# A change to a kernel

A Trainium2 kernel in raw Bass. Each change is traced through the code before it is run; then its result is given, and at the end why.

## The inputs

From the reference program:

~~~python
D_MODEL = 1024
BATCH = 1
SEQ = 256
DEPTH = 2
RET_HEADS = 8
RET_DK = 64
RET_DV = D_MODEL // RET_HEADS
RET_CHUNK = 128
RET_ROPE_BASE = 10000.0
ATT_HD = 64
ATT_HEADS = D_MODEL // ATT_HD
ATT_KV_HEADS = 4
WINDOW = 128
ATT_BLOCK = 128
ROPE_DIMS = ATT_HD // 4
ROPE_THETA = 500000.0
PEER_HEADS = 8
PEER_NKEYS = 128
PEER_EXPERTS = PEER_NKEYS * PEER_NKEYS
PEER_QDIM = 256
PEER_TOPK = 16
PEER_CHUNK = 128
EPS = 1e-6
NEG_INF = -1e30
kernel_name = "hybrid_retention_swa_peer_adaln"
_drawn_inputs = setup_inputs
def setup_inputs(seed: int = 0) -> dict:
    key = jax.random.key(seed)
    ks = jax.random.split(key, 18)
    D = D_MODEL
    in_w = 2 * RET_HEADS * RET_DK + 2 * RET_HEADS * RET_DV + ATT_HEADS * ATT_HD + 2 * ATT_KV_HEADS * ATT_HD + 2 * D
    nrm = jax.random.normal
    x = nrm(ks[0], (BATCH, SEQ, D), jnp.float32)
    c = nrm(ks[1], (BATCH, D), jnp.float32)
    positions = (jnp.arange(SEQ, dtype=jnp.int32)[None, :]
                 + jax.random.randint(ks[2], (BATCH, 1), 0, 1024, dtype=jnp.int32))
    ada_w = nrm(ks[3], (DEPTH, D, 6 * D), jnp.float32) * (0.2 * D ** -0.5)
    ada_b = nrm(ks[4], (DEPTH, 6 * D), jnp.float32) * 0.1
    norm1_g = 1.0 + 0.05 * nrm(ks[5], (DEPTH, D), jnp.float32)
    norm2_g = 1.0 + 0.05 * nrm(ks[6], (DEPTH, D), jnp.float32)
    w_in = nrm(ks[7], (DEPTH, D, in_w), jnp.float32) * D ** -0.5
    ret_gn_g = 1.0 + 0.05 * nrm(ks[8], (DEPTH, RET_HEADS * RET_DV), jnp.float32)
    sinks = 0.5 * nrm(ks[9], (DEPTH, ATT_HEADS), jnp.float32)
    w_out = nrm(ks[10], (DEPTH, D, D), jnp.float32) * D ** -0.5
    peer_wq = nrm(ks[11], (DEPTH, D, PEER_HEADS * PEER_QDIM), jnp.float32) * D ** -0.5
    peer_k1 = nrm(ks[12], (DEPTH, PEER_HEADS, PEER_NKEYS, PEER_QDIM // 2), jnp.float32) * (PEER_QDIM // 2) ** -0.5
    peer_k2 = nrm(ks[13], (DEPTH, PEER_HEADS, PEER_NKEYS, PEER_QDIM // 2), jnp.float32) * (PEER_QDIM // 2) ** -0.5
    peer_u = nrm(ks[14], (DEPTH, PEER_EXPERTS, D), jnp.float32) * D ** -0.5
    peer_v = nrm(ks[15], (DEPTH, PEER_EXPERTS, D), jnp.float32) * PEER_HEADS ** -0.5
    final_g = 1.0 + 0.05 * nrm(ks[16], (D,), jnp.float32)
    return {"x": x, "c": c, "positions": positions, "ada_w": ada_w, "ada_b": ada_b,
            "norm1_g": norm1_g, "norm2_g": norm2_g, "w_in": w_in, "ret_gn_g": ret_gn_g,
            "sinks": sinks, "w_out": w_out, "peer_wq": peer_wq, "peer_k1": peer_k1,
            "peer_k2": peer_k2, "peer_u": peer_u, "peer_v": peer_v, "final_g": final_g}
def setup_inputs(seed=0):
    import zlib
    import numpy as np
    out = dict(_drawn_inputs(seed))
    spreads = {}
    factors = {'norm1_g': 5.647, 'norm2_g': 5.557, 'ret_gn_g': 8.0, 'sinks': 32.762}
    for name, (base, spread) in spreads.items():
        noise = np.random.default_rng([zlib.crc32(name.encode()), seed]).standard_normal(out[name].shape)
        drawn = base * np.exp(spread * noise) if base else spread * noise
        out[name] = __import__('jax').numpy.asarray(drawn.astype(out[name].dtype))
    for name, factor in factors.items():
        out[name] = (out[name] * factor).astype(out[name].dtype)
    return out
~~~

## The kernel

This version passes the check below. Parts that the changes do not touch are left out, as marked.

~~~python
from contextlib import ExitStack
import concourse.bass as bass
import concourse.mybir as mybir
import numpy as np
F32 = mybir.dt.float32
F32R = mybir.dt.float32r
F16 = mybir.dt.float16
I32 = mybir.dt.int32
U32 = mybir.dt.uint32
ALU = mybir.AluOpType
ACT = mybir.ActivationFunctionType
AX_X = mybir.AxisListType.X
ds = bass.ds
P = 128
D = 1024
SEQ = 256
DEPTH = 2
EPS = 1e-6
KC = D // P
TB = SEQ // P
RH, RDK, RDV = 8, 64, 128
AH, AKV, AHD = 16, 4, 64
ATT_SCALE = AHD ** -0.5
RSTD_FACTOR = -0.5 / D
LOW_AT = 4
PH, NKEYS, TOPK = 8, 128, 16
UNITS = TB * PH
REMOVED = -3.0e38
C_RQ, C_RK, C_RV, C_AQ, C_AK, C_AV, C_GB, C_GA, C_RG = 0, 4, 8, 16, 24, 26, 28, 36, 44
V_HALF = 512
N_WIN = 52
N_ROT = 9
GA_RAW = 41
N_WOUT, N_WQ, N_U, N_V = KC, 2 * PH, NKEYS, NKEYS
B_WIN = 0
B_WOUT = B_WIN + N_WIN
B_WQ = B_WOUT + N_WOUT
B_U = B_WQ + N_WQ
B_V = B_U + N_U
N_TOKEN = C_AQ - C_RV + C_GB - C_AV
E_WIN = N_WIN - N_TOKEN
E_WQ, E_U, E_ALL = E_WIN, E_WIN + N_WQ, E_WIN + N_WQ + N_U
N_BLOCKS = B_V + N_V
RING = 4
LONG = 16
N_MOD = 6 * KC
SH1, SC1, G1, SH2, SC2, G2 = range(0, N_MOD, KC)
MOD_FIRST = 2 * KC
MOD_GROUP = 4
# ... lines 50 to 55 left out
SWAPS = 4
BATCH = 8
# ... lines 58 to 63 stand in the diff
W_PT0 = W_DS
W_HF = W_DS + RH * DW
# ... lines 66 to 80 left out
UNIT_BLOCKS = 5
Q_FIRST = 7
N_EARLY = N_WQ - Q_FIRST
N_U1 = UNIT_BLOCKS * UNITS - N_EARLY
TURN_AT = N_U1 + 2
G_FIRST = N_U1 + 5
# ... lines 87 to 91 left out
def evicted(m):
    if m >= B_WQ:
        return E_WQ + m - B_WQ
    return m - (C_AQ - C_RV) * (m >= C_AQ) - (C_GB - C_AV) * (m >= C_GB)
def score_heads(j):
    h = 8 * (j // 4) + 4 * (j % 2) + 2 * (j // 2 % 2)
    return h, h + 1
# ... lines 99 to 109 stand in the diff
V_C = V_SINK + DEPTH * AH
V_ALL = V_C + KC
# ... lines 112 to 120 left out
class Steps:
    def __init__(self, eng, sem):
        self.eng, self.sem, self.n, self.shift = eng, sem, 0, 0
    def done(self, ins):
        ins.then_inc(self.sem, 1)
        self.n += 1
        return self.n + self.shift
    def wait(self, value=None):
        self.eng.wait_ge(self.sem, self.n + self.shift if value is None else value)
    def link(self, ins):
        self.done(ins)
        self.wait()
    def loop(self, count, per, body, first=0):
        start = self.n
        with self.eng.Fori(first, count) as i:
            self.shift = (i - first) * per if per else 0
# ... lines 137 to 143 stand in the diff
            return ctx.enter_context(nc.sbuf_tensor(name, shape, dt))
        def sem(name):
            return ctx.enter_context(nc.semaphore(name))
        big = sb("big", [P, NKEYS * SEQ])
        xT = sb("xT", [P, KC, SEQ])
        h_both = sb("h_both", [P, 2, KC, SEQ], F32R)
        h_hi, h_lo = h_both[:, 0], h_both[:, 1]
        raw = sb("raw", [P, RING, D])
        w_hi = sb("w_hi", [P, 2, D], F32R)
        w_lo = sb("w_lo", [P, 2, D], F32R)
        p_hi = sb("p_hi", [P, 2, SEQ], F32R)
        p_lo = sb("p_lo", [P, 2, SEQ], F32R)
        cond = sb("cond", [P, D])
        hot1 = sb("hot1", [P, 2, BATCH, NKEYS])
        hot2 = sb("hot2", [P, 2, BATCH, NKEYS])
        mod_ring1 = hot2[:].rearrange("p s b n -> p s (b n)")
        con = sb("con", [P, K_ALL])
        vec = sb("vec", [P, V_ALL])
        mod = sb("mod", [P, DEPTH, N_MOD])
# ... lines 163 to 167 left out
        acted = sb("acted", [P, 2, SEQ])
        iota16 = sb("iota16", [P, NKEYS], F16)
# ... lines 170 to 179 stand in the diff
            if len(shape) == 1:
                return ap
            names = " ".join("abcd"[:len(shape)])
            return ap.rearrange(f"p ({names}) -> p {names}", **dict(zip("abcd", shape)))
# ... lines 184 to 201 left out
        res = hot1[:].rearrange("p s b n -> p (s b n)")[:, 0:3 * UNITS * TOPK].rearrange(
            "p (a u k) -> p a u k", a=3, u=UNITS)
        hot1h = hot1[:].rearrange("p s b n -> p (s b n)").bitcast(F16)[:, 0:2 * BATCH * NKEYS].rearrange(
            "p (s b n) -> p s b n", s=2, b=BATCH)
        hot2h = hot2[:].rearrange("p s b n -> p (s b n)").bitcast(F16).rearrange(
# ... lines 207 to 212 stand in the diff
        sig = words(W_S1, D)
        turned_at = words(W_S1 + D, 2, SEQ)
        raw_in = [sem(f"raw_in{s}") for s in range(RING)]
        hi_ready, lo_ready, block_done, out_taken = map(sem, ("hi_ready", "lo_ready", "block_done", "out_taken"))
        small_in, vec_in, x_in, c_in, pos_in = map(sem, ("small_in", "vec_in", "x_in", "c_in", "pos_in"))
        act_step, vec_step, unit_step = map(sem, ("act_step", "vec_step", "unit_step"))
        sig_c, cond_ready, angles, trig_made, trig_out, trig_in = map(sem, (
# ... lines 220 to 224 left out
        mod_used = sem("mod_used")
# ... lines 226 to 239 left out
        att_masked = sem("att_masked")
        merged, mhi_ready, mlo_ready = map(sem, ("merged", "mhi_ready", "mlo_ready"))
        score_ready, score_copied = map(sem, ("score_ready", "score_copied"))
        shifted, exped, gates_ready, choice_turned, choices_ready = map(sem, (
            "shifted", "exped", "gates_ready", "choice_turned", "choices_ready"))
        hot1_ready, hot2_pool, hot2_act, hot2_dve, gate_mat, gate_used = map(sem, (
            "hot1_ready", "hot2_pool", "hot2_act", "hot2_dve", "gate_mat", "gate_used"))
# ... lines 247 to 252 stand in the diff
        E, M, Y = (0, 1), (2, 3), (4, 5, 6, 7)
        block = ctx.enter_context(nc.Block())
        @block.sync
        def _(sp):
            def load(src, i, j, base, l):
                n = base + RING * i + j
                ge(sp, lo_ready, n - RING + 1)
                sp.dma_start(raw[:, j, :], src(l, RING * i + j)).then_inc(raw_in[j], 16)
# ... lines 261 to 300 left out
            for l in range(DEPTH):
                base = l * N_BLOCKS
                for q, (count, src) in enumerate(srcs):
# ... lines 304 to 327 left out
                    if q == 1:
# ... lines 329 to 331 left out
                        first = N_WOUT // RING
                    if q == 4 and l + 1 < DEPTH:
                        def both(i):
                            for j in range(RING):
                                load(src, i, j, base, l)
                                if j % 2:
# ... lines 338 to 350 stand in the diff
                                load(src, i, j, base, l)
                    if q == 1:
                        sp.wait_ge(att_out, TB * (l + 1))
                        sp.dma_start(words(W_KT, 2 * PH * NKEYS), keys[l]).then_inc(keys_in, 16)
                    base += count
            for k in range(0, KC, 2):
                sp.wait_ge(result, k + 2)
                sp.dma_start(out[:, k:k + 2, :], hf[:, k:k + 2, :]).then_inc(stored, 16)
            sp.wait_ge(stored, 16 * (KC // 2))
        @block.gpsimd
        def _(pool):
            for l in range(DEPTH):
                pool.wait_ge(choices_ready, 2 * (l + 1))
                pool.wait_ge(gates_ready, l + 1)
                def hot(i, first=False):
# ... lines 366 to 379 stand in the diff
            def round_hi(n, j):
                act.wait_ge(raw_in[j], (n - j) * (16 // RING) + 16)
                ge(act, block_done, n - 1)
                nc.scalar.copy(w_hi[:, j % 2, :], raw[:, j, :]).then_inc(hi_ready, 1)
            def take(n, dst, func, j):
                act.wait_ge(block_done, n + 1)
# ... lines 386 to 420 left out
            for l in range(DEPTH):
# ... lines 422 to 553 left out
                def fill(g):
                    lo, hi = M_PROD + 4 * g, min(M_PROD + 4 * g + 4, N_U)
                    nc.scalar.copy(acts[:, lo:hi, :].rearrange("p m (h t) -> p (m h) t", h=2),
# ... lines 557 to 563 stand in the diff
                        nc.scalar.activation(o, iota, ACT.Square, bias=rt[:, 1, col:col + 1], scale=-1.0).then_inc(act_step, 1)
                        st.n += 1
                    st.wait()
                    for t in range(ACT_TOK):
                        o = hot2[:, b % 2, POOL_TOK + t, :]
                        col = b * BATCH + POOL_TOK + t
                        last = nc.scalar.activation(o, o, ACT.Relu, bias=rt[:, 2, col:col + 1],
# ... lines 571 to 604 stand in the diff
                        if m == FILL_AT[0]:
                            act.wait_ge(score_used, l + 1)
                        fill(early + FILL_AT.index(m))
                    if m == N_U1 - 1:
                        act.wait_ge(shifted, l + 1)
                        nc.scalar.activation(res[:, 2, :, :], res[:, 2, :, :], ACT.Exp).then_inc(exped, 1)
                def outputs(i, end=False):
                    for j in range(RING):
                        m = RING * i + j
                        n = l * N_BLOCKS + B_V + m
                        if not (end and j >= 2):
                            act.wait_ge(block_done, n + 1)
                            round_p(m + 2, j % 2)
# ... lines 618 to 627 stand in the diff
                        act.wait_ge(block_done, (l + 1) * N_BLOCKS)
                    nc.scalar.activation(words(W_PJ, 4, 512)[:, g, :], bank(Y[2 * (g % 2) + g // 2]), ACT.Copy,
                                         scale=1.0 / GATE_SCALE).then_inc(y_copied, 1)
# ... lines 631 to 633 left out
        def _(dve):
            st = Steps(dve, vec_step)
# ... lines 636 to 730 left out
            for l in range(DEPTH):
# ... lines 732 to 896 left out
                def unit(at, j):
# ... lines 898 to 925 left out
                    if j == 4:
                        us.wait()
                        us.done(tt(pick, splf.unsqueeze(3).broadcast_to([P, 2, TOPK, TOPK]),
                                   iota[:, 0:TOPK].unsqueeze(1).unsqueeze(1).broadcast_to([P, 2, TOPK, TOPK]), ALU.is_equal))
                        us.wait()
# ... lines 931 to 936 stand in the diff
                        unit((m - Q_FIRST) // UNIT_BLOCKS, (m - Q_FIRST) % UNIT_BLOCKS)
                n0 = l * N_BLOCKS + B_U
                gt = res[:, 2, :, :]
# ... lines 940 to 946 stand in the diff
                       iota16[:].unsqueeze(1).broadcast_to([P, BATCH, P]), ALU.is_equal).then_inc(hot1_ready, 1)
# ... lines 948 to 951 left out
                    last.then_inc(hot2_dve, 1)
                def weigh(b, products):
                    if b == 0:
# ... lines 955 to 962 stand in the diff
                    g8 = ps[:, 2 + 2 * (b % 2):4 + 2 * (b % 2), :].rearrange("p h (t i) -> p i h t", t=BATCH // 2)
                    tt(a8, a8, g8, ALU.mult).then_inc(gate_used, 1)
# ... lines 965 to 976 stand in the diff
                    if m < N_U1:
                        unit((m + N_EARLY) // UNIT_BLOCKS, (m + N_EARLY) % UNIT_BLOCKS)
                    if m == N_U1 - 4:
                        us.wait()
                        nc.vector.tensor_copy(sums[:, 0:1], sums[:, 0:1]).then_inc(score_used, 1)
                    if m == N_U1 - 1:
                        us.wait()
                        us.link(tt(shift_w, gt, gt[:, :, 0:1].broadcast_to([P, UNITS, TOPK]), ALU.subtract))
                        nc.vector.tensor_copy(gt, shift_w).then_inc(shifted, 1)
                    if m == N_U1:
                        dve.wait_ge(exped, l + 1)
# ... lines 988 to 993 stand in the diff
                        us.done(nc.vector.tensor_copy(row16[:], bank(M[0])[:, SEQ:2 * SEQ]))
                        nc.vector.tensor_copy(rt[:, 1, :], bank(M[0])[:, 0:SEQ]).then_inc(choices_ready, 1)
                        us.link(ts(gate16[:, 1, :], turned_gate, GATE_SCALE, None, ALU.mult))
                        us.link(stt(gate16[:, 0, :], turned_gate, GATE_SCALE, gate16[:, 1, :], ALU.mult, ALU.subtract))
                        ts(neg[:], rt[:, 2, :].rearrange("p (b t) -> p b t", t=BATCH)[:, :, POOL_TOK:POOL_TOK + ACT_TOK], -2.0, None,
                           ALU.mult).then_inc(choices_ready, 1)
# ... lines 1000 to 1012 stand in the diff
                n0 = l * N_BLOCKS + B_V
                def outputs(i, ada_on=False, end=False):
                    for j in range(RING):
                        if not (end and j == RING - 1):
                            low_p(RING * i + j + 1, (j + 1) % 2)
                        if not (end and j == RING - 1 and l == DEPTH - 1):
# ... lines 1019 to 1039 stand in the diff
                scale(k).then_inc(result, 1)
# ... lines 1041 to 1062 stand in the diff
                if g == PE_GROUP:
                    pe.wait_ge(cond_t_ready, 1)
# ... lines 1065 to 1070 left out
            def project_pair(q, n, e):
# ... lines 1072 to 1091 left out
                with_lo(0, KC - 1).then_inc(block_done, 1)
# ... lines 1093 to 1095 left out
                with_lo(1, KC - 1).then_inc(block_done, 1)
            def stage(l, base, first, count):
# ... lines 1098 to 1104 stand in the diff
                    with pe.Fori(0, count // LONG) as i:
                        body(i, first + ahead, LONG)
            def square_sum(q, k):
                pe.wait_ge(sq_ready, KC * q + k + 1)
                last = mm(bank(E[1])[:, 0:SEQ], ones, sq[:, k, :], start=(k == 0), stop=(k == KC - 1))
                if k == KC - 1:
                    last.then_inc(ssq_ready, 1)
# ... lines 1112 to 1116 left out
            for l in range(DEPTH):
# ... lines 1118 to 1122 left out
                    def part(t, c, w, h):
                        return mm(o[t], h[:, 2 * q + c, P * t:P * (t + 1)], w[:, s, V_HALF * c:V_HALF * (c + 1)],
                                  start=(q == 0 and c == 0 and w is w_hi and h is h_hi),
                                  stop=(q == 3 and c == 1 and w is w_lo))
# ... lines 1127 to 1141 left out
                    def part(t, c, w, h):
                        return mm(bank(M[1])[:, SEQ * t:SEQ * (t + 1)], h[:, 4 * r + c, P * t:P * (t + 1)],
                                  w[:, s, SEQ * c:SEQ * (c + 1)],
                                  start=(r == 0 and c == 0 and t == 0 and w is w_hi and h is h_hi),
                                  stop=(r == 1 and c == 3 and w is w_lo), skip_group_check=True)
# ... lines 1147 to 1263 left out
                    def part(m, which):
                        w = (w_hi, w_hi, w_lo)[which][:, s, P * m:P * (m + 1)]
                        hi, lo = (h_hi[:, k, :], h_lo[:, k, :]) if k >= 2 else (p_hi[:, k, :], p_lo[:, k, :])
                        return mm(bank(4 + m // 2)[:, SEQ * (m % 2):SEQ * (m % 2 + 1)], w, (hi, lo, hi)[which],
                                  start=begin and which == 0 and m % 2 == 0, stop=close and which == 2,
                                  skip_group_check=True)
# ... lines 1270 to 1301 left out
                for m in range(2, N_WQ):
                    project(l * N_BLOCKS + B_WQ + m, l * EV + E_WQ + m, m % RING)
# ... lines 1304 to 1319 stand in the diff
                            k = BATCH // 2 * h + t
                            for c in (1, 0):
# ... lines 1322 to 1345 stand in the diff
                        n = l * N_BLOCKS + B_V + m
                        s = j % 2
                        pe.wait_ge(hi_ready, n + 1)
                        pe.wait_ge(phi_ready, l * N_V + m + 1)
                        for which in range(3):
                            if which == 1:
# ... lines 1352 to 1369 stand in the diff
                            last = part(1, t, f, which, False, which == 2)
                        if f and t:
# ... lines 1372 to 1378 stand in the diff
                        if k >= 2:
                            pe.wait_ge(x_ready, KC * (q - 1) + k - 1)
                        for t in range(TB):
                            src = words(W_PJ, 4, 512)[:, 2 * (k // 4) + t, P * (k % 4):P * (k % 4 + 1)]
                            last = turn(bank(M[k % 2])[:, P * t:P * (t + 1)], src, ident)
                        last.then_inc(y_turned, 1)
                    if k >= 2:
                        square_sum(q, k - 2)
def constants():
    con = np.zeros((P, K_ALL), np.float32)
# ... lines 1389 to 1394 left out
    r = np.arange(P) % 64
# ... lines 1396 to 1401 stand in the diff
    decay = np.concatenate([full, full[:, :, :P]], axis=2).transpose(1, 0, 2).astype(np.float32)
    q, k = np.arange(P)[:, None], np.arange(2 * P)[None, :]
    rel = q + P - k
    mask = np.where((rel >= 0) & (rel < P), 0.0, -1e30 / ATT_SCALE).astype(np.float32)
    return con, np.ascontiguousarray(decay.reshape(P, RH * DW)), mask
def kernel(x, c, positions, ada_w, ada_b, norm1_g, norm2_g, w_in, ret_gn_g, sinks, w_out,
# ... lines 1408 to 1410 left out
    arr = {k: np.asarray(a) for k, a in dict(
        x=x, c=c, positions=positions, ada_w=ada_w, ada_b=ada_b, norm1_g=norm1_g, norm2_g=norm2_g, w_in=w_in,
        ret_gn_g=ret_gn_g, sinks=sinks, w_out=w_out, peer_wq=peer_wq, peer_k1=peer_k1, peer_k2=peer_k2,
        peer_u=peer_u, peer_v=peer_v, final_g=final_g).items()}
# ... lines 1415 to 1419 left out
    con, decay, mask = constants()
    widths = dict(rq=512, rk=512, rv=1024, rg=1024, aq=1024, ak=256, av=256, ga=1024, gb=1024)
    at, start = {}, 0
    for name, w in widths.items():
        at[name] = np.arange(start, start + w)
# ... lines 1425 to 1428 left out
    win = blocks(arr["w_in"][:, :, order])
# ... lines 1430 to 1432 left out
    keys = np.stack([arr["peer_k1"], arr["peer_k2"]], axis=2)
# ... lines 1434 to 1437 left out
    ada = arr["ada_w"].transpose(0, 2, 1).reshape(DEPTH, N_MOD, P, D).copy()
    by_pe = slice(SC1 + 2 * PE_GROUP, SC1 + KC)
    ada[0, by_pe] = blocks(arr["ada_w"])[0, by_pe]
    ins = {
# ... lines 1442 to 1448 left out
        "wq": blocks(arr["peer_wq"]),
# ... lines 1450 to 1455 stand in the diff
    for name, a in ins.items():
# ... lines 1457 to 1464 left out
~~~

## The check

Each version is built for the chip and then run in the instruction-level simulator with its race detector on. The run must end, and the outputs must be finite and agree with the reference within bounds. A version can fail by a data race, a semaphore race, a deadlock, NaN or inf, wrong values, a read of memory that it has not written, or a refusal by the build. The simulator fills memory that was never written with NaN and refuses most reads of bytes that still belong to an earlier tile.

## Change 1, to the kernel above

~~~diff
--- before.py
+++ after.py
@@ -58,6 +58,17 @@
 N_GATE = SEQ // BATCH
 POOL_TOK, ACT_TOK = 3, 4
 GATE_SCALE = 1024.0
+N_SPARSE = 32
+SPARSE_LAYERS = (1,)
+N_PICK = PH * TOPK
+SP_GROUPS = P // N_SPARSE
+SP_STEPS = N_PICK // SP_GROUPS
+SP_SLOTS = 4
+SPREAD_AT = 19
+TOK_SPREAD_AT = 4
+TOK_AT = 7
+DOT_FIRST, MIX_FIRST, SP_SUM_AT = 2, 49, 96
+SP_ACT_AT = 48
 W_PJ = 0
 W_DS = W_PJ + N_WIN * SEQ
 DW = SEQ + P
@@ -99,11 +110,24 @@
 def unit_at(i):
     pair, half, one = i // 4, i // 2 % 2, i % 2
     return PH * half + 2 * pair + one, 2 * pair + half
-def gate_after(b):
-    return G_FIRST + b * 50 // N_GATE
+def sparse(l):
+    return l in SPARSE_LAYERS
+def dense_tokens(l):
+    return SEQ - N_SPARSE if sparse(l) else SEQ
+def n_gate(l):
+    return dense_tokens(l) // BATCH
+def gates_before(l):
+    return sum(n_gate(a) for a in range(l))
+def gate_after(l, b):
+    return G_FIRST + b * 50 // n_gate(l)
+def dot_at(j):
+    return DOT_FIRST + 4 * j // 3
+def mix_at(j):
+    return MIX_FIRST + 4 * j // 3
 K_ID, K_ONE, K_IOTA = 0, 128, 256
 K_FR, K_FA, K_EPS = 384, 385, 386
-K_ALL = 388
+K_SEL = 388
+K_ALL = K_SEL + N_SPARSE
 V_N1, V_N2, V_GN, V_FIN = 0, 16, 32, 48
 V_ADAB = 56
 V_SINK = V_ADAB + DEPTH * N_MOD
@@ -137,7 +161,7 @@
             body(i)
             assert self.n - start == per, (self.n - start, per)
         self.n, self.shift = start + (count - first) * per, 0
-def build(nc, x, c, positions, consts, decay, mask, vectors, ada, win, wout, wq, keys, u, v, out):
+def build(nc, x, c, positions, consts, decay, mask, vectors, ada, win, wout, wq, keys, u, v, u_rows, out):
     ctx = ExitStack()
     with ctx:
         def sb(name, shape, dt=F32):
@@ -170,10 +194,17 @@
         row16 = sb("row16", [P, SEQ], F16)
         neg = sb("neg", [P, N_GATE, ACT_TOK])
         cond_t = sb("cond_t", [P, KC])
+        spare = sb("spare", [P, 2 * N_PICK + 3 * SP_STEPS])
+        ident_r = sb("ident_r", [P, P], F32R)
         ps = ctx.enter_context(nc.psum_tensor("ps", [P, 8, 512], F32))
         trig_dram = nc.dram_tensor("trig_scratch", [P, 4 * SEQ], F32, kind="Internal").ap()
         ident, ones, iota = (con[:, a:a + P] for a in (K_ID, K_ONE, K_IOTA))
         eps = con[:, K_EPS:K_EPS + 1]
+        sel = con[:, K_SEL:K_SEL + N_SPARSE]
+        picked = spare[:, 0:2 * N_PICK].rearrange("p (a k) -> p a k", a=2)
+        spread = spare[:, 2 * N_PICK:2 * N_PICK + 2 * SP_STEPS].rearrange("p (a k) -> p a k", a=2)
+        dots = spare[:, 2 * N_PICK + 2 * SP_STEPS:]
+        h_tok = cond
         def words(at, *shape):
             n = int(np.prod(shape))
             ap = big[:, at:at + n]
@@ -207,6 +238,10 @@
             "p (s b n c) -> p s b c n", s=2, b=BATCH, c=2)
         gate16 = rt[:, 2, :].bitcast(F16).rearrange("p (t c) -> p c t", c=2)
         acts = words(0, NKEYS, SEQ)
+        mixed = words(0, D)
+        rows_in = [t[:].rearrange("p s b n -> p (s b n)")[:, D * a:D * (a + 1)] for t in (hot1, hot2) for a in range(2)]
+        u_flat = u_rows
+        v_flat = v.rearrange("l m p d -> (l m p) d")
         rot_tmp = words(W_ROT, 2, 2, SEQ)
         rs = words(W_VTOK, 3, SEQ)
         tw = words(W_HF, 8, SEQ)
@@ -247,6 +282,11 @@
         ones_ready, score_used, producted = map(sem, ("ones_ready", "score_used", "producted"))
         phi_ready, plo_ready = map(sem, ("phi_ready", "plo_ready"))
         y_done, y_copied, y_turned = map(sem, ("y_done", "y_copied", "y_turned"))
+        ident_ready, picks_ready, picks_spread = map(sem, ("ident_ready", "picks_ready", "picks_spread"))
+        tok_turned, tok_copied, row_used, sp_gelu, sp_weighed = map(sem, (
+            "tok_turned", "tok_copied", "row_used", "sp_gelu", "sp_weighed"))
+        tok_spread = sem("tok_spread")
+        row_in = [sem(f"row_in{a}") for a in range(SP_SLOTS)]
         result, stored = map(sem, ("result", "stored"))
         EV = E_ALL
         bank = lambda b: ps[:, b, :]
@@ -338,13 +378,28 @@
                                     mod_load(MOD_V + 2 * i + j // 2, j // 2, MOD_V + 2 * i + j // 2 - 1)
                         for j in range(RING):
                             load(src, 0, j, base, l)
-                        sp.wait_ge(gate_used, (l + 1) * N_GATE)
+                        sp.wait_ge(gate_used, gates_before(l + 1))
                         for s in range(2):
                             mod_load(MOD_V + s, s, 0)
                         n_both = (DEPTH * N_MOD - MOD_V) // 2
                         with sp.Fori(1, n_both) as i:
                             both(i)
                         first = n_both
+                    if q == 3 and sparse(l):
+                        with sp.Fori(first, TOK_SPREAD_AT) as i:
+                            for j in range(RING):
+                                load(src, i, j, base, l)
+                        sp.wait_ge(tok_copied, 2)
+                        for g in range(SP_GROUPS - 1):
+                            sp.dma_start(h_tok[N_SPARSE * g:N_SPARSE * (g + 1), :], h_tok[P - N_SPARSE:P, :]).then_inc(tok_spread, 16)
+                        with sp.Fori(TOK_SPREAD_AT, SPREAD_AT) as i:
+                            for j in range(RING):
+                                load(src, i, j, base, l)
+                        sp.wait_ge(picks_ready, 1)
+                        for g in range(SP_GROUPS):
+                            sp.dma_start(spread[N_SPARSE * g:N_SPARSE * (g + 1)],
+                                         picked[P - N_SPARSE:P, :, SP_STEPS * g:SP_STEPS * (g + 1)]).then_inc(picks_spread, 16)
+                        first = SPREAD_AT
                     if first < count // RING:
                         with sp.Fori(first, count // RING) as i:
                             for j in range(RING):
@@ -366,14 +421,24 @@
                     for s in range(2):
                         b = 2 * i + s
                         if not first:
-                            pool.wait_ge(gate_mat, l * N_GATE + b - 1)
+                            pool.wait_ge(gate_mat, gates_before(l) + b - 1)
                         for t in range(POOL_TOK):
                             col = ds(b * BATCH + t, 1)
                             last = nc.gpsimd.tensor_scalar(hot2[:, s, t, :], iota, rt[:, 1, col], rt[:, 2, col],
                                                            ALU.is_equal, ALU.mult)
                         last.then_inc(hot2_pool, 1)
-                for i in range(N_GATE // 2):
+                for i in range(n_gate(l) // 2):
                     hot(i, i == 0)
+                if sparse(l):
+                    pool.wait_ge(picks_spread, 16 * SP_GROUPS)
+                    pool.wait_ge(gate_mat, gates_before(l + 1))
+                    for j in range(2 * SP_STEPS):
+                        if j >= SP_SLOTS:
+                            pool.wait_ge(row_used, j - SP_SLOTS + 1)
+                        k = j % SP_STEPS
+                        nc.gpsimd.indirect_dma_start(
+                            rows_in[j % SP_SLOTS], None, u_flat if j < SP_STEPS else v_flat,
+                            bass.IndirectOffsetOnAxis(spread[:, 0, k:k + 1].bitcast(U32), 0)).then_inc(row_in[j % SP_SLOTS], 16)
         @block.scalar
         def _(act):
             st = Steps(act, act_step)
@@ -557,7 +622,7 @@
                                    ones.unsqueeze(1).broadcast_to([P, 2 * (hi - lo), P])).then_inc(ones_ready, 1)
                 def hot(b):
                     if b >= 2:
-                        act.wait_ge(gate_mat, l * N_GATE + b - 1)
+                        act.wait_ge(gate_mat, gates_before(l) + b - 1)
                     for t in range(ACT_TOK):
                         o = hot2[:, b % 2, POOL_TOK + t, :]
                         col = b * BATCH + POOL_TOK + t
@@ -571,34 +636,41 @@
                                                     scale=neg[:, b, t:t + 1])
                     last.then_inc(hot2_act, 1)
                 def round_p(m, s):
-                    nc.scalar.copy(p_hi[:, s, :], acts[:, ds(m, 1), :].rearrange("p a t -> p (a t)")
+                    nc.scalar.copy(p_hi[:, s, 0:nd], acts[:, ds(m, 1), 0:nd].rearrange("p a t -> p (a t)")
                                    ).then_inc(phi_ready, 1)
+                nd = dense_tokens(l)
                 n_fill = (N_PROD + 3) // 4
                 early = (28672 // SEQ - M_PROD) // 4
                 assert n_fill - early == len(FILL_AT)
                 nc.scalar.activation(small[:, 0, 3, 0:1], eps, ACT.Gelu)
                 for m in range(N_U):
                     n = l * N_BLOCKS + B_U + m
-                    for b in range(N_GATE):
-                        if gate_after(b) - 1 == m:
+                    for b in range(n_gate(l)):
+                        if gate_after(l, b) - 1 == m:
                             if b == 0:
                                 act.wait_ge(choices_ready, 2 * (l + 1))
                             hot(b)
                     if m == N_U - 1:
-                        act.wait_ge(gate_used, (l + 1) * N_GATE)
+                        act.wait_ge(gate_used, gates_before(l + 1))
                         for s in range(2):
                             round_p(s, s)
                     round_hi(n + 2, (n + 2) % RING)
                     act.wait_ge(block_done, n + 1)
                     if m < M_PROD:
-                        o = acts[:, m:m + 1, :]
+                        o = acts[:, m:m + 1, 0:nd]
                     else:
                         if m >= M_PROD + 2:
                             act.wait_ge(producted, l * N_PROD + m - M_PROD - 1)
-                        o = acted[:, m % 2:m % 2 + 1, :]
-                    nc.scalar.activation(o, bank(E[m % 2])[:, 0:SEQ], ACT.Gelu).then_inc(out_taken, 1)
+                        o = acted[:, m % 2:m % 2 + 1, 0:nd]
+                    nc.scalar.activation(o, bank(E[m % 2])[:, 0:nd], ACT.Gelu).then_inc(out_taken, 1)
                     if m == 2:
                         copy_scores(3)
+                    if sparse(l) and m in (TOK_AT + 2, TOK_AT + 3):
+                        half = m - TOK_AT - 2
+                        if half == 0:
+                            act.wait_ge(tok_turned, 1)
+                            act.wait_ge(mod_used, DEPTH * N_MOD)
+                        nc.scalar.copy(h_tok[P - N_SPARSE:P, 512 * half:512 * (half + 1)], bank(M[half])[P - N_SPARSE:P]).then_inc(tok_copied, 1)
                     if 8 <= m < 8 + 4 * early and m % 4 == 0:
                         fill((m - 8) // 4)
                     if m in FILL_AT:
@@ -618,10 +690,16 @@
                         if not (end and (j == 3 or j == 2 and l == DEPTH - 1)):
                             round_hi(n + 2, (j + 2) % RING)
                 act.wait_ge(producted, (l + 1) * N_PROD)
-                st.loop(N_V // RING - 1, 0, outputs)
+                if sparse(l):
+                    st.loop(SP_ACT_AT // RING, 0, outputs)
+                    act.wait_ge(row_used, SP_STEPS)
+                    nc.scalar.activation(dots, dots, ACT.Gelu).then_inc(sp_gelu, 1)
+                    st.loop(N_V // RING - 1, 0, outputs, first=SP_ACT_AT // RING)
+                else:
+                    st.loop(N_V // RING - 1, 0, outputs)
                 root_table()
                 outputs(N_V // RING - 1, end=True)
-                for g in range(4):
+                for g in range(0 if sparse(l) else 4):
                     if g < 3:
                         act.wait_ge(y_done, 3 * l + g + 1)
                     else:
@@ -931,6 +1009,9 @@
                         us.done(tt(pick, pick, idf.unsqueeze(2).broadcast_to([P, 2, TOPK, TOPK]), ALU.mult))
                         us.wait()
                         us.done(nc.vector.tensor_reduce(res[:, 0:2, i, :], pick, AX_X, ALU.add))
+                nd = dense_tokens(l)
+                if sparse(l):
+                    nc.vector.tensor_copy(ident_r[:], ident).then_inc(ident_ready, 1)
                 for m in range(1, N_WQ):
                     low(l * N_BLOCKS + B_WQ + m + 1, (B_WQ + m + 1) % RING)
                     if m >= Q_FIRST:
@@ -940,7 +1021,7 @@
                 shift_w = s0.rearrange("p (a b) -> p a b", a=UNITS)
                 def hot(b):
                     if b >= 2:
-                        dve.wait_ge(gate_mat, l * N_GATE + b - 1)
+                        dve.wait_ge(gate_mat, gates_before(l) + b - 1)
                     if b == 0:
                         dve.wait_ge(choices_ready, 2 * (l + 1))
                     tt(hot1h[:, b % 2], row16[:, b * BATCH:(b + 1) * BATCH].unsqueeze(2).broadcast_to([P, BATCH, P]),
@@ -955,8 +1036,8 @@
                         dve.wait_ge(ones_ready, (l + 1) * ((N_PROD + 3) // 4))
                         dve.wait_ge(out_taken, l * EV + E_U + M_PROD)
                     else:
-                        dve.wait_ge(gate_used, l * N_GATE + b)
-                    dve.wait_ge(gate_mat, l * N_GATE + b + 1)
+                        dve.wait_ge(gate_used, gates_before(l) + b)
+                    dve.wait_ge(gate_mat, gates_before(l) + b + 1)
                     if products:
                         dve.wait_ge(producted, l * N_PROD + products)
                     a8 = acts[:, :, b * BATCH:(b + 1) * BATCH].rearrange("p i (h t) -> p i h t", h=2)
@@ -965,12 +1046,41 @@
                 def product(m, weighed):
                     dve.wait_ge(out_taken, l * EV + E_U + m + 1)
                     if weighed:
-                        dve.wait_ge(gate_used, l * N_GATE + weighed)
-                    tt(acts[:, m, :], acts[:, m, :], acted[:, m % 2, :], ALU.mult).then_inc(producted, 1)
+                        dve.wait_ge(gate_used, gates_before(l) + weighed)
+                    tt(acts[:, m, 0:nd], acts[:, m, 0:nd], acted[:, m % 2, 0:nd], ALU.mult).then_inc(producted, 1)
                 def low_p(m, s):
                     dve.wait_ge(phi_ready, l * N_V + m + 1)
-                    tt(p_lo[:, s, :], acts[:, ds(m, 1), :].rearrange("p a t -> p (a t)"),
-                       p_hi[:, s, :].bitcast(F32), ALU.subtract).then_inc(plo_ready, 1)
+                    tt(p_lo[:, s, 0:nd], acts[:, ds(m, 1), 0:nd].rearrange("p a t -> p (a t)"),
+                       p_hi[:, s, 0:nd].bitcast(F32), ALU.subtract).then_inc(plo_ready, 1)
+                def stage_picks():
+                    tail = slice(P - N_SPARSE, P)
+                    a1, a2, g = (res[tail, a, PH:2 * PH, :].rearrange("p h k -> p (h k)") for a in range(3))
+                    number, weight = picked[tail, 0, :], picked[tail, 1, :]
+                    us.link(stt(number, a2, float(NKEYS), a1, ALU.mult, ALU.add))
+                    us.wait()
+                    ts(number.bitcast(U32), number, float(l * NKEYS * NKEYS), None, ALU.add).then_inc(picks_ready, 1)
+                    us.done(ts(weight, g, GATE_SCALE, None, ALU.mult))
+                    us.wait()
+                def dot(j):
+                    if j == 0:
+                        dve.wait_ge(tok_spread, 16 * (SP_GROUPS - 1))
+                    dve.wait_ge(row_in[j % SP_SLOTS], 16 * (j // SP_SLOTS + 1))
+                    row = rows_in[j % SP_SLOTS]
+                    nc.vector.tensor_tensor_reduce(row, row, h_tok[:], 1.0, 0.0, ALU.mult, ALU.add,
+                                                   dots[:, j:j + 1]).then_inc(row_used, 1)
+                def weigh_dots():
+                    dve.wait_ge(sp_gelu, 1)
+                    tt(dots, dots, spread[:, 1, :], ALU.mult).then_inc(sp_weighed, 1)
+                def mix(j):
+                    n = SP_STEPS + j
+                    dve.wait_ge(row_in[n % SP_SLOTS], 16 * (n // SP_SLOTS + 1))
+                    row = rows_in[n % SP_SLOTS]
+                    if j == 0:
+                        dve.wait_ge(sp_weighed, 1)
+                        ts(mixed, row, dots[:, j:j + 1], None, ALU.mult).then_inc(row_used, 1)
+                    else:
+                        dve.wait_ge(row_used, n)
+                        stt(mixed, row, dots[:, j:j + 1], mixed, ALU.mult, ALU.add).then_inc(row_used, 1)
                 weighed = products = 0
                 for m in range(N_U):
                     low(n0 + m + 1, (n0 + m + 1) % RING)
@@ -988,6 +1098,9 @@
                         us.link(nc.vector.tensor_reduce(sums, gt, AX_X, ALU.add))
                         us.link(nc.vector.reciprocal(sums, sums))
                         tt(gt, gt, sums.unsqueeze(2).broadcast_to([P, UNITS, TOPK]), ALU.mult).then_inc(gates_ready, 1)
+                        if sparse(l):
+                            dve.wait_ge(gates_ready, l + 1)
+                            stage_picks()
                     if m == TURN_AT + 1:
                         dve.wait_ge(choice_turned, l + 1)
                         turned_gate = bank(M[1])[:, 0:SEQ]
@@ -1000,13 +1113,13 @@
                     if m > M_PROD:
                         product(m - 1, weighed)
                         products += 1
-                    for b in range(N_GATE):
-                        if gate_after(b) == m - 1:
+                    for b in range(n_gate(l)):
+                        if gate_after(l, b) == m - 1:
                             weigh(b, products)
                             weighed += 1
-                        if gate_after(b) - 1 == m:
+                        if gate_after(l, b) - 1 == m:
                             hot(b)
-                assert weighed == N_GATE
+                assert weighed == n_gate(l)
                 low_p(0, 0)
                 product(N_U - 1, weighed)
                 dve.wait_ge(producted, (l + 1) * N_PROD)
@@ -1019,21 +1132,43 @@
                             low(n0 + RING * i + j + 1, (j + 1) % RING)
                         if ada_on and j % 2:
                             mod_block(j // 2, i * 16 + 16 * (MOD_WIN // 2 + 1))
+                        if sparse(l):
+                            for k in range(SP_STEPS):
+                                if dot_at(k) == RING * i + j:
+                                    dot(k)
+                                if mix_at(k) == RING * i + j:
+                                    mix(k)
+                            if RING * i + j == SP_ACT_AT:
+                                weigh_dots()
                     if ada_on:
                         mod_bias(2 * i + MOD_V, 2 * i + MOD_V + 2)
                 first = 0
                 if l + 1 < DEPTH:
                     first = (DEPTH * N_MOD - MOD_V) // 2
                     st.loop(first, 1, lambda i: outputs(i, True))
-                st.loop(N_V // RING - 1, 0, outputs, first=first)
+                if sparse(l):
+                    for i in range(N_V // RING - 1):
+                        outputs(i)
+                else:
+                    st.loop(N_V // RING - 1, 0, outputs, first=first)
                 outputs(N_V // RING - 1, end=True)
                 if l + 1 < DEPTH:
                     gains(l + 1, V_N1 + KC * (l + 1), SC1, 0, KC)
                 else:
                     st.link(ts(alpha[:], vec[:, V_FIN:V_FIN + KC], RSTD_FACTOR, None, ALU.mult))
+                if sparse(l):
+                    st.link(ts(mod[:, l, G2:G2 + KC], mod[:, l, G2:G2 + KC], 1.0 / GATE_SCALE, None, ALU.mult))
                 for k in range(KC):
-                    dve.wait_ge(y_turned, KC * l + k + 1)
-                    stt(xT[:, k, :], bank(M[k % 2])[:, 0:SEQ], mod[:, l, G2 + k:G2 + k + 1], xT[:, k, :],
+                    if not sparse(l):
+                        dve.wait_ge(y_turned, KC * l + k + 1)
+                        y = bank(M[k % 2])[:, 0:SEQ]
+                    else:
+                        if k < KC - 2:
+                            dve.wait_ge(y_done, 3 * l + k // 2 + 1)
+                        else:
+                            dve.wait_ge(block_done, (l + 1) * N_BLOCKS)
+                        y = bank(Y[k // 2])[:, SEQ * (k % 2):SEQ * (k % 2 + 1)]
+                    stt(xT[:, k, :], y, mod[:, l, G2 + k:G2 + k + 1], xT[:, k, :],
                         ALU.mult, ALU.add).then_inc(x_ready, 1)
             rstd_chain(2 * DEPTH)
             for k in range(KC):
@@ -1041,22 +1176,22 @@
         @block.tensor
         def _(pe):
             mm, turn = nc.tensor.matmul, nc.tensor.transpose
-            def project(n, e, j, both=False):
+            def project(n, e, j, both=False, nd=SEQ):
                 s = j % 2
                 pe.wait_ge(hi_ready, n + 1)
                 ge(pe, out_taken, e - 1)
-                o = bank(E[s])[:, 0:SEQ]
+                o = bank(E[s])[:, 0:nd]
                 for k in range(KC):
                     w = w_hi[:, s, P * k:P * (k + 1)]
                     if both:
                         mm(bank(E[s]).rearrange("p (a t) -> p a t", a=2), w, h_both[:, :, k, :], start=(k == 0), stop=False,
                            skip_group_check=True)
                     else:
-                        mm(o, w, h_hi[:, k, :], start=(k == 0), stop=False)
-                        mm(o, w, h_lo[:, k, :], start=False, stop=False)
+                        mm(o, w, h_hi[:, k, 0:nd], start=(k == 0), stop=False)
+                        mm(o, w, h_lo[:, k, 0:nd], start=False, stop=False)
                 pe.wait_ge(lo_ready, n + 1)
                 for k in range(KC):
-                    last = mm(o, w_lo[:, s, P * k:P * (k + 1)], h_hi[:, k, :], start=False, stop=(k == KC - 1),
+                    last = mm(o, w_lo[:, s, P * k:P * (k + 1)], h_hi[:, k, 0:nd], start=False, stop=(k == KC - 1),
                               skip_group_check=both)
                 last.then_inc(block_done, 1)
             def first_scales(g):
@@ -1098,7 +1233,7 @@
                 def body(i, first, blocks):
                     for j in range(blocks):
                         m = base + first + blocks * i + j
-                        project(l * N_BLOCKS + m, l * EV + evicted(m), (first + j) % RING)
+                        project(l * N_BLOCKS + m, l * EV + evicted(m), (first + j) % RING, nd=dense_tokens(l))
                 ahead = count if count < 2 * LONG else count % LONG
                 body(0, first, ahead)
                 if count > ahead:
@@ -1304,16 +1439,30 @@
                     if m in (5, 9, 13):
                         scores((m - 5) // 4)
                 for m in range(2):
-                    project(l * N_BLOCKS + B_U + m, l * EV + E_U + m, m % RING)
+                    project(l * N_BLOCKS + B_U + m, l * EV + E_U + m, m % RING, nd=dense_tokens(l))
                 scores(3)
-                stage(l, B_U, 2, N_U1 - 2)
+                def turn_tokens():
+                    pe.wait_ge(score_copied, 8 * (l + 1))
+                    pe.wait_ge(ident_ready, 1)
+                    for k in range(KC):
+                        for h in (h_hi, h_lo):
+                            last = mm(bank(M[k // 4])[:, P * (k % 4):P * (k % 4 + 1)], h[:, k, SEQ - P:SEQ], ident_r[:],
+                                      start=(h is h_hi and k % 4 == 0), stop=(h is h_lo and k % 4 == 3), skip_group_check=True)
+                    last.then_inc(tok_turned, 1)
+                if sparse(l):
+                    stage(l, B_U, 2, TOK_AT - 2)
+                    turn_tokens()
+                    stage(l, B_U, TOK_AT, N_U1 - TOK_AT)
+                else:
+                    stage(l, B_U, 2, N_U1 - 2)
                 def gate(b):
+                    g = gates_before(l)
                     if b >= 2:
-                        pe.wait_ge(gate_used, l * N_GATE + b - 1)
-                    pe.wait_ge(hot1_ready, l * N_GATE + b + 1)
-                    pe.wait_ge(hot2_dve, l * N_GATE + b + 1)
-                    pe.wait_ge(hot2_act, l * N_GATE + b + 1)
-                    pe.wait_ge(hot2_pool, l * N_GATE + b + 1)
+                        pe.wait_ge(gate_used, g + b - 1)
+                    pe.wait_ge(hot1_ready, g + b + 1)
+                    pe.wait_ge(hot2_dve, g + b + 1)
+                    pe.wait_ge(hot2_act, g + b + 1)
+                    pe.wait_ge(hot2_pool, g + b + 1)
                     for h in range(2):
                         for t in range(BATCH // 2):
                             o = bank(2 + 2 * (b % 2) + h)[:, P * t:P * (t + 1)]
@@ -1322,24 +1471,31 @@
                                 last = mm(o, hot2h[:, b % 2, k, c, :], hot1h[:, b % 2, k, :], start=(c == 1), stop=(c == 0))
                     last.then_inc(gate_mat, 1)
                 for m in range(N_U1, N_U):
-                    project(l * N_BLOCKS + B_U + m, l * EV + E_U + m, m % RING)
+                    project(l * N_BLOCKS + B_U + m, l * EV + E_U + m, m % RING, nd=dense_tokens(l))
                     if m == TURN_AT:
                         pe.wait_ge(gates_ready, l + 1)
                         pe.wait_ge(score_copied, 8 * (l + 1))
+                        if sparse(l):
+                            pe.wait_ge(tok_copied, 2)
                         for a in range(3):
                             for t in range(TB):
                                 o = bank(M[a // 2])[:, SEQ * (a % 2) + P * t:SEQ * (a % 2) + P * (t + 1)]
                                 last = turn(o, res[:, a, PH * t:PH * (t + 1), :].rearrange("p a k -> p (a k)"), ident)
                         last.then_inc(choice_turned, 1)
-                    for b in range(N_GATE):
-                        if gate_after(b) == m:
+                    for b in range(n_gate(l)):
+                        if gate_after(l, b) == m:
                             if b == 0:
                                 pe.wait_ge(choices_ready, 2 * (l + 1))
                             gate(b)
+                nd = dense_tokens(l)
                 def part(s, t, f, which, begin, close):
                     pp, vv = ((p_hi, w_hi), (p_lo, w_hi), (p_hi, w_lo))[which]
                     return mm(bank(Y[2 * t + f]), pp[:, s, P * t:P * (t + 1)], vv[:, s, 512 * f:512 * (f + 1)],
                               start=begin, stop=close, skip_group_check=True)
+                def part_y(s, c, which, begin):
+                    pp, vv = ((p_hi, w_hi), (p_lo, w_hi), (p_hi, w_lo))[which]
+                    return mm(bank(Y[c // 2])[:, SEQ * (c % 2):SEQ * (c % 2) + nd], vv[:, s, P * c:P * (c + 1)], pp[:, s, 0:nd],
+                              start=begin and c % 2 == 0, stop=False, skip_group_check=True)
                 def outputs(i, blocks, first=False):
                     for j in range(blocks):
                         m = RING * i + j
@@ -1352,18 +1508,46 @@
                                 pe.wait_ge(plo_ready, l * N_V + m + 1)
                             if which == 2:
                                 pe.wait_ge(lo_ready, n + 1)
-                            for t in range(TB):
-                                for f in range(2):
-                                    last = part(s, t, f, which, first and j == 0 and which == 0, False)
+                            begin = first and j == 0 and which == 0
+                            if sparse(l):
+                                for c in range(KC):
+                                    last = part_y(s, c, which, begin)
+                            else:
+                                for t in range(TB):
+                                    for f in range(2):
+                                        last = part(s, t, f, which, begin, False)
                         last.then_inc(block_done, 1)
+                def sum_mixed():
+                    pe.wait_ge(row_used, 2 * SP_STEPS)
+                    for c in range(KC):
+                        at = SEQ * (c % 2) + nd
+                        mm(bank(Y[c // 2])[:, at:at + N_SPARSE], mixed[:, P * c:P * (c + 1)], sel, start=False, stop=False,
+                           skip_group_check=True)
                 outputs(0, RING, first=True)
-                with pe.Fori(1, N_V // RING - 1) as i:
-                    outputs(i, RING)
+                if sparse(l):
+                    with pe.Fori(1, SP_SUM_AT // RING) as i:
+                        outputs(i, RING)
+                    sum_mixed()
+                    with pe.Fori(SP_SUM_AT // RING, N_V // RING - 1) as i:
+                        outputs(i, RING)
+                else:
+                    with pe.Fori(1, N_V // RING - 1) as i:
+                        outputs(i, RING)
                 outputs(N_V // RING - 1, RING - 1)
                 n = (l + 1) * N_BLOCKS - 1
                 pe.wait_ge(hi_ready, n + 1)
                 pe.wait_ge(plo_ready, (l + 1) * N_V)
                 pe.wait_ge(lo_ready, n + 1)
+                q = 2 * l + 2
+                if sparse(l):
+                    for c in range(KC):
+                        for which in range(3):
+                            last = part_y(1, c, which, False)
+                        if c % 2:
+                            last.then_inc(block_done if c == KC - 1 else y_done, 1)
+                    for k in range(KC):
+                        square_sum(q, k)
+                    continue
                 for f in range(2):
                     for t in range(TB):
                         for which in range(3):
@@ -1372,7 +1556,6 @@
                             last.then_inc(block_done, 1)
                         else:
                             last.then_inc(y_done, 1)
-                q = 2 * l + 2
                 for k in range(KC + 2):
                     if k < KC:
                         pe.wait_ge(y_copied, 4 * l + (4 if k >= KC // 2 else 2))
@@ -1396,6 +1579,7 @@
     con[:, K_FR] = np.where(r < 32, -1, 1) * inv_r[r % 32]
     con[:, K_FA] = np.where(r < 16, np.where(r < 8, -1, 1) * inv_a[r % 8], 0)
     con[:, K_EPS] = EPS
+    con[:, K_SEL:K_SEL + N_SPARSE] = np.tile(np.eye(N_SPARSE), (SP_GROUPS, 1))
     log_g = np.log(1.0 - np.power(2.0, -5.0 - np.arange(RH)))
     diff = np.arange(SEQ)[None, :] - np.arange(P)[:, None]
     full = np.where(diff >= 0, np.exp(log_g[:, None, None] * np.maximum(diff, 0)), 0) * RDK ** -0.5
@@ -1450,6 +1634,7 @@
         "keys": keys.transpose(0, 4, 1, 2, 3).reshape(DEPTH, P, 2 * PH * NKEYS),
         "u": u5.transpose(0, 2, 4, 3, 1).reshape(DEPTH, NKEYS, P, D),
         "v": arr["peer_v"].reshape(DEPTH, NKEYS, NKEYS, D).transpose(0, 2, 1, 3),
+        "u_rows": arr["peer_u"].reshape(DEPTH, NKEYS, NKEYS, D).transpose(0, 2, 1, 3).reshape(-1, D),
     }
     nc = bacc.Bacc("TRN2", target_bir_lowering=False, num_devices=1, dynamic_dma_scratch_size=4096)
     arrays, args = {}, []
~~~

### Trace

1. The diff, hunk by hunk.
- Constants: `N_SPARSE = 32`, layer 1 sparse, `SP_STEPS` = 128/4 = 32, four row slots, `SPREAD_AT = 19`, `TOK_SPREAD_AT = 4`, `TOK_AT = 7`, `SP_ACT_AT = 48`.
- Helpers: `n_gate(l)` is 32 for layer 0 and 28 for layer 1; `gates_before`, `gate_after(l, b)`, `dot_at`, `mix_at`; `con` grows by 32 columns for `sel`.
- Buffers: `spare` holds `picked`, `spread`, `dots`; `ident_r`; `h_tok = cond`; `mixed` = acts words 0..1023; `rows_in` lies over hot1 and hot2.
- Semaphores: `ident_ready`, `picks_ready`, `picks_spread`, `tok_*`, `row_used`, `row_in[4]`, `sp_gelu`, `sp_weighed`.
- SP: a broadcast of the tokens and a spread of the picks inserted into the u loads. Pool: 64 indirect row gathers.
- ACT: dense work cut to `nd` = 224 columns, token copy from M banks, GELU on `dots`, and the y copies dropped for layer 1.
- DVE: `stage_picks`, `dot`, `weigh_dots`, `mix`, and y taken directly from the Y banks.
- PE: `turn_tokens`, `part_y`, `sum_mixed`, new closing order. Host: `sel` pattern, `u_rows`.

2. Gate counts. Layer 0 uses 32 batches, so `gates_before(1)` = 32 and `gates_before(2)` = 60. Every user of `gate_mat`, `gate_used`, `hot1_ready` and `hot2_*` has the new base. Pool's loop runs `n_gate(l) // 2` = 14 for layer 1, giving 28 increments of `hot2_pool`. These agree.

3. Token turn. PE runs blocks 2..6, then `turn_tokens` waits `score_copied` 16 and `ident_ready` 1. ACT reaches `copy_scores(3)` at m = 2, before PE's block 7 is needed. Each M bank gets start only at `k % 4 == 0` with h_hi; the other column ranges find cleared bits and overwrite, then h_lo adds. ACT copies at m = 9 and 10 after `tok_turned`; the wait on `mod_used` protects `cond`. `TURN_AT` later reuses M behind `pe.wait_ge(tok_copied, 2)`. Closed by that wait.

4. Does SP stall the loads that ACT needs before `tok_copied` 2? SP has issued i = 0..3, blocks 0..15. ACT at m = 10 rounds block 12. Enough is loaded. The three broadcasts write partitions 0..95 from 96..127, and `dot(0)` waits 48. Closed.

5. Does `sp.wait_ge(picks_ready, 1)` deadlock? Before it, i up to 18 loads blocks through 75. `N_U1` = 80 − 9 = 71, so `stage_picks` runs at DVE m = 71, whose `low` needs block 72. Loaded, and DVE gets there.

6. What does `picks_ready` cover? DVE order in `stage_picks`:
`us.link(stt(number, a2, ...))`, then `ts(number.bitcast(U32), number, ...).then_inc(picks_ready, 1)`, and only then `us.done(ts(weight, g, GATE_SCALE, None, ALU.mult))` followed by `us.wait()`.
So the count reaches 1 on completion of the number conversion, while the `weight` write, `picked[96:128, 1, :]`, is a later instruction. SP then issues four DMAs with source `picked[P - N_SPARSE:P, :, SP_STEPS * g:SP_STEPS * (g + 1)]`; the middle index takes both a = 0 and a = 1, so weight is read.

7. Could something else order the weight write before those reads? The weight increments the `us` semaphore, and `us.wait()` is a DVE wait only. SP's preceding wait, in `load` for i = 18, j = 3, is `lo_ready` at base + 75 − 4 + 1 = base + 72, which means block 71 has been lowered. That happens at m = 70, before `stage_picks`. SP's next loads, i = 19, come after the DMAs in program order. No other wait stands between. The Trainium skill (the architecture overview) says engines run in parallel and synchronize only through semaphores, so the DMA read and the DVE write of the weight are unordered.

8. Would timing hide it? The DMA start costs far more than a 128-element DVE op, so the values may well land in time and the numbers come out finite. That is an accident of latency; the race detector looks for an ordering, and none exists.

9. Row slots. Pool gather j ≥ 4 waits `row_used` j − 3; `dot` and `mix` wait 16·(n // 4 + 1) on that slot's own semaphore, so one DMA per slot is in flight. The first gathers wait `gate_mat` 60, after hot1 and hot2 are last read by PE. hot1 also held `res`, already turned by then. Closed by `pool.wait_ge(row_used, j - SP_SLOTS + 1)`.

10. `mixed` over acts rows 0..3: first written at m = 49, after DVE `low_p(50)` waited `phi_ready` for 51 copies, so rows 0..3 are read. `mix_at(31)` = 49 + 41 = 90, ahead of PE's `sum_mixed` at block 96, which waits `row_used` 64. ACT GELU waits 32, with `dot_at(31)` = 43 < 48; `weigh_dots` waits `sp_gelu`. No cycle.

11. PSUM at the end: begin clears each Y bank at even c; odd c overwrites on clear bits; columns 224..255 stay clear until `sum_mixed` overwrites them. `y_done` rises after c = 1, 3, 5 and `block_done` after 7, matching DVE's `3 * l + k // 2 + 1` and `block_done` waits, each for its own bank.

12. Weighing: the remaining structure closes. The unsignalled weight write of steps 6 and 7 is unordered on every schedule, and it involves SBUF bytes `picked[96:128, 1, :]` written by DVE and read by SP's DMAs. The forecast is a data race report there.

Verdict before the run: it fails with a data race (chance of passing: 6 in 100).

### Result

The version failed with a data race.

~~~text
RaceCondition: Single-core race (core 0)
READ(spare) without proper synchronization with prior op WRITE(spare) which is DVE instruction #2300, but this READ is only synchronized with DVE instructions through #2299. The current op is SDMA packets on HWDGE queue of SP (qSPDynamicHW) engines 0,1,2,3,4,5,6,7,8,9,10,11,12,13,14,15 (#668 on engine 0).
Prior Instruction I-8647 : DVE TensorScalarPtr out=[dt.float32@spare_set+33920:[[352, 32], [1, 128]]] in=[dt.float32@hot1_set+197248:[[2048, 32], [1, 128]], 1024] op0=AluOpType.mult reverse0=False op1=AluOpType.bypass reverse1=False apply_transpose=False is_tensor_scalar_addr=False is_scalar_tensor_tensor=False is_tensor_tensor_scan=False negate_second_output=False  update:S[unit_step]++1
Current Instruction I-863 :  SP DMACopy wait:S[picks_ready]>=1 out=[dt.float32@spare_set+256:[[352, 32], [32, 2], [1, 32]]] in=[dt.float32@spare_set+33792:[[352, 32], [128, 2], [1, 32]]] queue=qSPDynamicHW mode=Copy oob_is_err=True cce_op=AluOpType.bypass single_packet=False ant_dge_precooked=False  update:S[picks_spread]+=16
~~~

## Trying a fix

Step 6 found this fault. DVE #2300 is the `weight` multiply, which updates `unit_step`; #2299 is the number conversion that raises `picks_ready`. The SP copy I-863 waits for `picks_ready` 1 and reads both rows. The weight must therefore complete before that increment.

~~~diff
--- before.py
+++ after.py
@@ -1057,9 +1057,7 @@
                     a1, a2, g = (res[tail, a, PH:2 * PH, :].rearrange("p h k -> p (h k)") for a in range(3))
                     number, weight = picked[tail, 0, :], picked[tail, 1, :]
+                    us.done(ts(weight, g, GATE_SCALE, None, ALU.mult))
                     us.link(stt(number, a2, float(NKEYS), a1, ALU.mult, ALU.add))
-                    us.wait()
                     ts(number.bitcast(U32), number, float(l * NKEYS * NKEYS), None, ALU.add).then_inc(picks_ready, 1)
-                    us.done(ts(weight, g, GATE_SCALE, None, ALU.mult))
-                    us.wait()
                 def dot(j):
                     if j == 0:
~~~

The wait in `us.link` now covers both the weight and the first number write, so the conversion that raises `picks_ready` follows both. Its reads of `res` are also complete there. The `unit_step` count still grows by two and `picks_ready` by one, and no new wait crosses engines. The remaining risk is a later fault in the indirect gathers, the `mixed` accumulation or the values, which this race stopped the run from reaching. Chance of passing: 77 in 100.

The patched version passed the check.

The run confirms that the race on `spare` is gone and that no later fault stops the check, so the risk named in the forecast did not show; the patched version was not run on a chip. The patch cures the fault. The signal to SP now follows the weight write as well, and the gathers, the split of the tokens and the weighing stay. The move of the weight line and the removal of the two `us.wait()` lines were tested only together.

## Why change 1 failed

The deciding rule, from the message and the code, is that a semaphore covers only what has completed by its increment; the Trainium skill's architecture overview says that engines synchronize only through semaphores. Nothing protected these lines before the change, because `picked` and its copy by SP are new with it.

A chip could be harmed too: nothing orders the read after the write, so stale weights could be spread. DMA latency likely hides it in most runs (not run).

The trace in hindsight. The forecast of the trace was right, by the right cause. Steps 6 and 7 decided it and hold. The recounts hold: 80 − 9 = 71, blocks through 75, `gates_before(2)` = 60, `mix_at(31)` = 90, `dot_at(31)` = 43. The pass of the patched version, which differs from the failing one only in `stage_picks`, bears out in the simulator the closings on row slots, `mixed`, the token turn and the Y banks. The latency remark in step 8 stays not run. Step 7 leans on `ge`, `low` and `us`, whose definitions are left out; the message bears out its conclusion. The patch leans on `us` too: the message shows that the weight write updates `unit_step`, and the printed class `Steps` shows what `link` waits for.

To carry over. When one semaphore releases a DMA that reads several fields of a buffer, check that every write to every field it reads has completed before the increment, or is ordered before the DMA by another wait, not merely that the last write stands near the increment.
